# A change to a kernel

A Trainium2 kernel in raw Bass. Each change is traced through the code before it is run; then its result is given, and at the end why.

## The inputs

From the reference program:

~~~python
D_MODEL = 1024
BATCH = 1
SEQ = 512
DEPTH = 1
GRID_W = 64
CTX_LEN = 256
HEAD_DIM = 64
ATT_W = D_MODEL // 2
NA_HEADS = ATT_W // HEAD_DIM
NA_ROWS_MAX = 8
NA_COLS = 16
NA_QCOLS = 16
SG_W = D_MODEL // 4
SG_GROUPS = 4
SG_CHUNK = 128
CV_W = D_MODEL // 4
CV_GROUPS = 4
CV_KERNEL = 31
MIX_W = ATT_W + SG_W + CV_W
N_IN = 3 * ATT_W + 2 * SG_W + 2 * CV_W
D_FF = 256 * ((8 * D_MODEL // 3 + 255) // 256)
FFN_KERNEL = 3
EPS = 1e-6
NEG_INF = -1e30
ATT_HEADS = 8
ATT_WIDTH = ATT_HEADS * HEAD_DIM
CONV_GROUPS = 8
CONV_WIDTH = D_MODEL - ATT_WIDTH
CONV_K = 3
FFN_CONV_K = 3
D_FF_2 = 2816
Q_BLOCK = 128
RMS_EPS = 1e-6
IN_COLS = 3 * ATT_WIDTH + 3 * CONV_WIDTH + 2 * D_MODEL
IN_SPLITS = (ATT_WIDTH, 2 * ATT_WIDTH, 3 * ATT_WIDTH,
             3 * ATT_WIDTH + CONV_WIDTH, 3 * ATT_WIDTH + 2 * CONV_WIDTH,
             3 * ATT_WIDTH + 3 * CONV_WIDTH, 3 * ATT_WIDTH + 3 * CONV_WIDTH + D_MODEL)
_drawn_inputs = setup_inputs
def setup_inputs(seed=0):
    out = dict(first_inputs(seed))
    for name, value in second_inputs(seed + 1).items():
        if name != "x":
            out[name + "_2"] = value
    return out
def setup_inputs(seed=0):
    import zlib
    import numpy as np
    out = dict(_drawn_inputs(seed))
    spreads = {}
    factors = {'norm1_g': 2.992,
     'na_rpb': 4.91,
     'sg_norm_g': 6.116,
     'sg_norm_b': 8.0,
     'sg_b': 3.152,
     'cv_b': 8.0,
     'cv_norm_g': 18.297,
     'cv_norm_b': 40.027,
     'ffn_conv_b': 21.477,
     'norm2_g': 6.006}
    for name, (base, spread) in spreads.items():
        noise = np.random.default_rng([zlib.crc32(name.encode()), seed]).standard_normal(out[name].shape)
        drawn = base * np.exp(spread * noise) if base else spread * noise
        out[name] = __import__('jax').numpy.asarray(drawn.astype(out[name].dtype))
    for name, factor in factors.items():
        out[name] = (out[name] * factor).astype(out[name].dtype)
    return out
~~~

## The kernel

This version passes the check below. Parts that the changes do not touch are left out, as marked.

~~~python
from contextlib import ExitStack
import numpy as np
import concourse.bass as bass
from concourse import mybir
from concourse.alu_op_type import AluOpType as ALU
F32 = mybir.dt.float32
F32R = mybir.dt.float32r
ACT = mybir.ActivationFunctionType
AX = mybir.AxisListType
P = 128
D = 1024
KC = D // P
# ... lines 13 to 40 left out
COLUMN_SIZES = [
    ("ada_b", 6 * KC), ("ada_b4", 4 * KC), ("norm1_g2", 2 * KC), ("norm2_g", KC), ("final_norm_g", KC),
# ... lines 43 to 71 left out
OUT_SPLIT = 5
# ... lines 73 to 80 left out
class Loads:
    def __init__(self, io):
        self.io, self.load, self.tile_load, self.where, self.first, self.n_rows = io, [], [], [], {}, EARLY_ROWS
    def row(self):
        self.load.append(("row", self.io["ada_rows"][self.n_rows, :, :], SLOT, self.n_rows))
        self.n_rows += 1
    def tile(self, group, src, n, k0, count):
        self.first.setdefault(group, len(self.tile_load))
        self.tile_load.append(len(self.load))
        self.where.append((k0, count, n))
        self.load.append(("tile", src, n, len(self.tile_load) - 1))
    def block(self, group, name, o):
        w = self.io[name]
        at = 0
        for n in split_sizes(w.shape[2]):
            self.tile(group, w[o, :, at:at + n, :], n * P, at, n)
            at += n
    def wide(self, group, name, t):
        w = self.io[name]
        self.tile(group, w[t, :, :, :], w.shape[2] * w.shape[3], t * w.shape[2], w.shape[2])
def load_order(io):
    l = Loads(io)
    for t in range(KC // 2):
        l.wide("v", "w_v", t)
    for group, name, o in (
            ("g0", "w_cv", 1), ("a0", "w_cv", 0), ("k0", "w_k", 0), ("q0", "w_q", 0), ("g1", "w_cv", 3), ("a1", "w_cv", 2),
            ("k1", "w_k", 1), ("q1", "w_q", 1), ("v0", "w_sg_v", 0), ("v1", "w_sg_v", 1), ("k2", "w_k", 2), ("q2", "w_q", 2),
            ("u0", "w_sg_u", 0), ("u1", "w_sg_u", 1), ("k3", "w_k", 3), ("q3", "w_q", 3)):
        l.block(group, name, o)
        if "k1" in l.first and group != "k3":
            l.row()
# ... lines 112 to 121 stand in the diff
        l.block("up", "w_ffn_up", f)
        l.block("up", "w_ffn_up", FC + f)
        if l.n_rows < 4 * KC and f >= 2:
            l.row()
    for o in range(KC):
        l.block("down", "w_ffn_down", o)
    for o in range(2 * AC):
        l.block("qk2", "w_qk2", o)
    for t in range(4):
        l.wide("v2", "w_v2", t)
    for kind, *of in BETWEEN:
        if kind == "conv":
            l.block("between", "w_conv3", 3 * of[0] + of[1])
        else:
            l.block("between", "w_gates2", of[0])
    for o in range(KC):
        l.block("merge", "w_gates2", KC + o)
        l.block("merge", "w_att2", o)
        l.block("merge", "w_convb2", o)
    for o in range(KC):
        l.block("out2", "w_out2", o)
# ... lines 143 to 149 left out
def mixer_order(first):
# ... lines 151 to 178 left out
    for o in range(OUT_SPLIT):
# ... lines 180 to 225 left out
def two_blocks(nc, io, out):
    with ExitStack() as whole:
        def sb(stack, name, shape, dt=F32):
            return stack.enter_context(nc.sbuf_tensor(name, shape, dt))
        def semaphore(name):
            return whole.enter_context(nc.semaphore(name))
        x = sb(whole, "x_res", [P, KC, T])
        h_hi = sb(whole, "h_hi", [P, KC, T], F32R)
# ... lines 234 to 237 left out
        mod = sb(whole, "mod", [P, 6 * KC])
        gain = sb(whole, "gain", [P, KC])
        squares = sb(whole, "squares", [P, 2, T])
        normed = sb(whole, "normed", [P, 2, T])
        exact = sb(whole, "exact", [P, 2, T])
# ... lines 243 to 320 left out
        def cols_of(name):
            at, n = COLUMNS[name]
            return cols[:, at:at + n]
# ... lines 324 to 333 left out
        probs, probs_t = (squares, normed), (exact, probs_more)
# ... lines 335 to 344 left out
        loads = load_order(io)
        W = loads.first
        N_TILES = len(loads.tile_load)
# ... lines 348 to 356 left out
        row_load = [i for i, entry in enumerate(loads.load) if entry[0] == "row"]
        MIXER, STEPS = mixer_order(W), stick_order()
        s_c, s_cols, s_consts, s_crow, s_xc, s_sg_small, s_vmid, s_out = (
            semaphore(f"in_{n}") for n in ("c", "cols", "consts", "crow", "xc", "sg_small", "vmid", "out"))
# ... lines 361 to 366 left out
        s_used = semaphore("tile_used")
# ... lines 368 to 382 left out
        class NormSems:
            def __init__(self, at, **others):
                self.square, self.add, self.sum, self.root, self.factor, self.spread = (
                    Count(*of) for of in zip(norm_sems[at], norm_base[at]))
                for i, (n, counted) in enumerate(NORM_COUNTS.items()):
# ... lines 388 to 402 left out
        h_ctx.plain, h_ctx.exact, h_ctx.hi, h_ctx.lo = (Count(semaphore(f"context_{n}"), 0) for n in ("plain", "exact", "hi", "lo"))
        s_factor, s_factor_ctx, s_xn, s_mods, s_gains, s_mod = (
            semaphore(n) for n in ("factor", "factor_ctx", "x_normed", "mods", "gains", "mod"))
        s_cv_gate, s_cv_in, s_tap_v = (semaphore(n) for n in ("cv_gate", "cv_in", "tap_v"))
        s_gelu_v, s_gelu_u, s_sg_turned, s_sg_copied, s_sg_centred, s_sg_root, s_sg_ready, s_sg_mixed, s_sg_done = (
            semaphore(n) for n in ("gelu_v", "gelu_u", "sg_turned", "sg_copied", "sg_centred", "sg_root", "sg_ready",
                                   "sg_mixed", "sg_done"))
        s_k_sum, s_k, s_v_sum, s_v, s_q = (semaphore(n) for n in ("k_sum", "k", "v_sum", "v", "q"))
        s_scores, s_max, s_exp, s_recip, s_probs, s_over, s_copied, s_values = (
            semaphore(n) for n in ("scores", "max", "exp", "recip", "probs", "over", "copied", "values"))
        s_gmean, s_gsquare, s_gcentred, s_groot, s_gfactor, s_gspread, s_gnorm, s_cv_out = (
            semaphore(n) for n in ("g_mean", "g_square", "g_centred", "g_root", "g_factor", "g_spread", "g_norm", "cv_out"))
        s_att, s_mix_hi, s_mix_lo, s_x1, s_late = (semaphore(n) for n in ("att", "mix_hi", "mix_lo", "x1", "late_out"))
        s_up_centre, s_up_conv, s_up_silu, s_up_act, s_a_hi, s_a_lo = (
            semaphore(n) for n in ("up_centre", "up_conv", "up_silu", "up_act", "a_hi", "a_lo"))
        s_x1f, s_x1n, s_down_half = semaphore("x1_ffn"), semaphore("x1_normed"), Count(s_late, OUT_SPLIT + 1)
        s_out2_half = Count(s_late, OUT_SPLIT + 2)
        s_minus, s_qk2, s_v2_sum, s_v2 = (semaphore(n) for n in ("minus", "qk2", "v2_sum", "v2"))
        s_zsum, s_third, s_zabs, s_zexp, s_zln, s_spf, s_sp, s_zall, s_zexpw, s_zval, s_gate_raw = (
            semaphore(f"stick_{n}") for n in ("scores", "third", "abs", "exp", "ln", "softplus", "sp", "sums", "weights", "values", "gate"))
        s_cc, s_ccx, s_cc_centre, s_ccb, s_cnv_hi, s_cnv_lo, s_att_hi, s_att_lo = (
            semaphore(n) for n in ("cc", "ccx", "cc_centre", "ccb", "cnv_hi", "cnv_lo", "att_hi", "att_lo"))
        s_gate_a, s_gate_c, s_ga, s_gc, s_m_sum, s_m_hi, s_m_lo = (
            semaphore(n) for n in ("gate_a", "gate_c", "gated_a", "gated_c", "merged", "m_hi", "m_lo"))
        s_y, s_yn, s_x2_v = (semaphore(n) for n in ("y", "y_normed", "x2_v"))
        s_x1_total, s_cross, s_cross_add, s_x2_total = (semaphore(n) for n in ("x1_total", "cross", "cross_add", "x2_total"))
        s_up2_centre, s_up2_conv, s_up2_gelu, s_up2_act, s_a2_hi, s_a2_lo = (
            Count(sem, FC) for sem in (s_up_centre, s_up_conv, s_up_silu, s_up_act, s_a_hi, s_a_lo))
        s_y2_half, s_last, s_last_sq, s_last_add, s_last_sum, s_last_root, s_last_f, s_last_spread = (
            semaphore(n) for n in ("y2_half", "last", "last_square", "last_add", "last_sum", "last_root", "last_factor",
                                   "last_spread"))
        s_y2, s_yn2, s_x3 = Count(s_y, OUT_UNITS), Count(s_yn, 2 * KC), Count(s_x2_v, 2 * KC)
        STICK_PARTS = (slice(0, 2), slice(2, STICK))
        def stick_place(n, j):
            return {0: (n, 0), 1: (2 + n, 0), 2: (4, n * 2 * P), 3: (2 + n, 3 * P)}[j]
        def stick_columns(n, j, t=None):
            b, at = stick_place(n, j)
            return b, slice(at + ((j if t is None else t) - j) * P, at + (TT - j) * P)
        VALUES_BANK, BETWEEN_BANKS = STICK, NORM_BANKS
# ... lines 442 to 448 stand in the diff
        TAP_PRODUCTS = 124
        PAIRS = [(c, b) for c in range(AC) for b in range(CBLK)]
        def last_two_bank(n, half):
            return 2 * half + n
        def piece(half, k):
            i = KC * half + k
            return normed[:, i // 2 % 2, HALVES[i % 2]]
        OUTPUT_UNITS = [(o, slice(0, T)) for o in range(KC - 3)] + [(o, HALVES[half]) for half in range(2) for o in range(KC - 3, KC)]
        Y_SQUARES, CROSS, SCALED_SQUARES = range(3)
        totals = [exact[:, 0, :], products[:, 0, :], products[:, 1, :]]
        parts_of = [exact[:, 1, :], products[:, 2, :], products[:, 3, :]]
        def added_before(u):
            return sum(1 for v in range(1, u) if OUTPUT_UNITS[v][0] < KC - 1)
        def early_at(i):
            slot = EARLY_SLOTS[i]
            return early[:, slot, :, :], (s_early[slot], 16 * EARLY_SLOTS[:i + 1].count(slot))
        def tensor_program(e):
            freed = {}
            def free(b):
                if b in freed:
                    e.wait_ge(*freed[b])
# ... lines 470 to 476 left out
            def linear_steps(t, n_tiles, b, src_hi, src_lo, ready=None, need=None):
                for i in range(n_tiles):
                    k0, count, _ = loads.where[t + i]
# ... lines 480 to 494 left out
            def side_by_side(t, banks, src_hi, src_lo, ready, need=None):
                parts = [tile_of(t + i) for i in range(2)]
                k0, count, _ = loads.where[t]
# ... lines 498 to 506 left out
            def half_steps(t, b, half, src_hi, src_lo, at=0, order=range(KC), ready=None, need=None, done=None):
                hi, lo = tile_of(t)
                tok = HALVES[half]
                for j, k in enumerate(order):
# ... lines 511 to 578 left out
            def values_high(k, banks, src, ready):
# ... lines 580 to 584 left out
                for n, b in enumerate(banks):
# ... lines 586 to 589 left out
                for n, b in enumerate(banks):
                    e.matmul(bank[b][:, :], src[:, k, n * P:(n + 1) * P], lo[:, w], start=False, stop=False)
            def values_low(k, banks, src, ready):
# ... lines 593 to 595 left out
                for n, b in enumerate(banks):
# ... lines 597 to 625 left out
            norm_sum(n_ctx, k_ctx[:, 0, :], squares[:, 0, 0:CTX], CT)
# ... lines 627 to 672 left out
            def out_product(o, t, j, b, chunks):
                hi, lo = tile_of(t)
                if j == 0:
                    free(b)
                e.wait_ge(s_mix_lo, j + 1)
                k, w = OUT_ORDER[j], slice(j * P, (j + 1) * P)
                done = product(bank[b][:, :], hi[:, w], lo[:, w], h_hi[:, k, :], h_lo[:, k, :], j == 0, j == chunks - 1)
                if j == chunks - 1:
                    done.then_inc(s_used, 1)
            def scores(i):
# ... lines 683 to 688 left out
                for n, part in enumerate((low, high)):
                    e.matmul(bank[n][:, 0:ROWS * SPAN], q_loc[part, c, b * P:(b + 1) * P], k_loc[part, c, span], start=True, stop=True)
                for n, part in enumerate((low, high)):
# ... lines 692 to 703 left out
            def weighted(i):
# ... lines 705 to 713 left out
                for s, v in enumerate(values):
                    for n, part in enumerate((low, high)):
# ... lines 716 to 720 left out
                if b == CBLK - 1:
                    freed[ob] = (s_att, c + 1) if c < 2 else (s_mix_lo, KC - AC + c + 1)
# ... lines 723 to 757 left out
            def group_spread(c, b):
                free(b)
                e.wait_ge(s_gfactor, 1)
                for t in range(TT):
                    for g, part in enumerate((low, high)):
# ... lines 763 to 767 left out
            for kind, *of in MIXER:
                if kind == "scores":
                    scores(*of)
                elif kind == "turn":
                    turn_over(*of)
                elif kind == "values":
                    weighted(*of)
                elif kind == "product":
                    own_product(*of)
                elif kind == "context":
                    context_product(*of)
                elif kind == "sg_turn":
                    gate_turned(*of)
                elif kind == "sg_mix":
                    gate_mixed(*of)
                elif kind == "mean":
                    group_mean(*of)
                elif kind == "group_square":
                    group_squares(of[1])
                elif kind == "group_spread":
                    group_spread(*of)
                elif kind == "out":
                    o, t, j, b, last = of
# ... lines 791 to 806 stand in the diff
                e.wait_ge(*n_two.add.at(KC - 1 + 2 * half))
                sum_over_partitions(b, exact[:, 0, tok], NT, True, True).then_inc(n_two.sum.sem, 1)
            def second_spread(half):
                b, at = NORM_BANKS[half], NT * half
                e.wait_ge(*n_two.factor.at(half + 1))
                spread(b, rstd[:, at:at + NT], NT).then_inc(n_two.spread.sem, 1)
                freed[b] = h_two.plain.at(KC * (half + 1))
            for n, o in enumerate(LAST_TWO):
                half_linear(W["full1"] + n, last_two_bank(n, 0), 0, h_hi, h_lo, order=OUT_ORDER, done=s_late)
                freed[last_two_bank(n, 0)] = (s_x1, 2 * OUT_SPLIT + 2 + n)
            for n, o in enumerate(LAST_TWO):
                steps = half_steps(W["full1"] + n, last_two_bank(n, 1), 1, h_hi, h_lo, order=OUT_ORDER, done=s_used)
                for j, _ in enumerate(steps):
                    if (n, j) == (0, 5):
                        second_sum(0)
                    elif (n, j) == (1, 0):
                        second_spread(0)
                freed[last_two_bank(n, 1)] = (s_x1, 2 * OUT_SPLIT + 4 + n)
            def second_ready(half, k):
                return h_two.lo.chunk(KC * half + k)
            turn = UP_TURN
            tiles, places = [W["up"] + n for n in range(3)], [(turn + n) % 6 for n in range(3)]
# ... lines 829 to 843 left out
            def down_half(half):
                b, tok = (turn + half) % 6, HALVES[half]
                free(b)
                for t in range(W["down"] + 3 * (KC - 1), W["down"] + 3 * KC):
                    k0, count, _ = loads.where[t]
# ... lines 849 to 898 left out
            for i in range(4):
                k0, count, _ = loads.where[W["v2"] + i]
                hi, lo = tile_of(W["v2"] + i)
                for t, b in enumerate(v_banks):
# ... lines 903 to 911 left out
            for t, b in enumerate(v_banks):
# ... lines 913 to 944 left out
            def stick_sums(c):
                every = slice(0, T)
                e.wait_ge(s_sp, 4 * c + 2)
                for b in (0, 1):
                    add_up(b, every, tri, b, every)
                e.wait_ge(s_sp, 4 * c + 4)
                for b in (2, 3, 4):
                    add_up(b, every, tri, b, every)
# ... lines 953 to 960 left out
            def stick_values(c):
# ... lines 962 to 964 left out
                for j in range(TT):
                    for n, part in enumerate((low, high)):
# ... lines 967 to 1019 left out
            def output_spreads(half):
# ... lines 1021 to 1023 left out
                for n, norm in enumerate((n_post, n_four)):
# ... lines 1025 to 1028 left out
            for u in range(KC - 3, OUT_UNITS):
                o, half = (u, 0) if u < KC else (u - 3, 1)
                b = (turn + o) % 6
                for j, _ in enumerate(half_steps(W["out2"] + o, b, half, m_hi, m_lo, done=s_used if half else s_late)):
# ... lines 1033 to 1060 left out
            def last_product(half, i):
                t = W["down2"] + 3 * o + i
                k0, count, _ = loads.where[t]
# ... lines 1064 to 1074 left out
            def last_sums(half):
# ... lines 1076 to 1080 left out
                sum_over_partitions(b, squares[:, half, 0:HALF], NT, False, True).then_inc(s_last_sum, 1)
# ... lines 1082 to 1095 left out
        def scalar_program(e):
            kept = 0
            def prepare(upto):
                nonlocal kept
                for t in range(kept, min(upto, N_TILES)):
                    i, n = loads.tile_load[t], loads.where[t][2]
                    e.wait_ge(s_raw[i % RAW], 16 * (i // RAW + 1))
                    (hi, _), last = kept_at(t)
                    if last >= 0:
                        e.wait_ge(s_used, last + 1)
                    e.activation(hi[:, 0:n], raw[:, i % RAW, 0:n], ACT.Copy).then_inc(s_hi, 1)
                kept = max(kept, upto)
# ... lines 1108 to 1138 left out
            for k in range(KC):
                e.wait_ge(s_x[k // 2], 16)
                square(n_one, k, x[:, k, :], exact[:, 0, :], squares[:, (k - 1) % 2, :])
# ... lines 1142 to 1145 left out
            prepare(1)
            modulated(0)
            modulated(1)
            prepare(2)
            e.wait_ge(s_xc, 16)
            for k in range(KC):
                if k == 5:
                    modulated(2)
                square(n_ctx, k, xc[:, k, :], k_ctx[:, 0, :], squares[:, (k - 1) % 2, 0:CTX])
            modulated(3)
            root(n_ctx, CT)
            prepare(3)
# ... lines 1158 to 1168 left out
            prepare(4)
# ... lines 1170 to 1175 left out
            prepare(W["g0"] + 2)
# ... lines 1177 to 1195 left out
            prepare(W["g0"] + 3)
# ... lines 1197 to 1224 left out
            def after_product(group, t, b):
# ... lines 1226 to 1241 left out
                prepare(t + 4)
# ... lines 1243 to 1255 left out
            for kind, *of in MIXER:
# ... lines 1257 to 1269 left out
                elif kind == "product":
# ... lines 1271 to 1275 left out
                    if (group, last) == ("q3", True):
                        for n, src in enumerate((q_loc[:, 0, :], q_loc[:, 1, :], sg_out[:, 0, :], sg_out[:, 1, :])):
# ... lines 1278 to 1282 left out
                elif kind == "context":
                    group, t, j, b, last = of
                    if last:
                        take_context_keys(int(group[1]), t, b)
                        prepare(t + 4)
# ... lines 1288 to 1296 left out
                elif kind == "group_spread":
                    c, b = of
                    e.wait_ge(s_gnorm, c + 1)
                    e.activation(cv_acc[:, c, :], cv_acc[:, c, :], ACT.Silu, scale=col("cv_norm_g", c),
                                 bias=col("cv_norm_b", c)).then_inc(s_cv_out, 1)
                    e.wait_ge(s_cv_out, c + 1)
                    split_hi(cv_acc[:, c, :], h_hi[:, AC + SC + c, :], s_mix_hi)
                elif kind == "out":
                    o, t, j, b, last = of
                    if last:
                        prepare(t + 4)
            def x1_square(n, count, src, dst):
                e.wait_ge(s_x1, count)
                if n >= 3:
                    e.wait_ge(*n_two.add.at(min(n, KC - 1) - 2))
                e.activation(dst, src, ACT.Square).then_inc(n_two.square.sem, 1)
            def second_root(half):
                at = NT * half
                e.wait_ge(*n_two.sum.at(half + 1))
                e.activation(std[:, at:at + NT], bank[NORM_BANKS[half]][:, 0:NT], ACT.Sqrt, scale=1.0 / D,
                             bias=col("eps")).then_inc(n_two.root.sem, 1)
            def second_hi(half, k):
# ... lines 1319 to 1329 stand in the diff
                x1_square(KC - 2 + n, 2 * OUT_SPLIT + 2 + n, x[:, o, HALVES[0]], squares[:, 1 - n, HALVES[0]])
            second_root(0)
            prepare(W["up"] + 2)
            x1_square(KC, 2 * OUT_SPLIT + 4, x[:, LAST_TWO[0], HALVES[1]], squares[:, 1, HALVES[1]])
            e.wait_ge(s_mod, 2)
            for k in range(3):
                second_hi(0, k)
            x1_square(KC + 1, 2 * OUT_SPLIT + 5, x[:, LAST_TWO[1], HALVES[1]], squares[:, 0, HALVES[1]])
            for k in range(3, 6):
                second_hi(0, k)
            second_root(1)
            e.preload_act_table(ACT.Silu)
            prepare(W["up"] + 3)
            for k in range(6, KC):
                second_hi(0, k)
            for k in range(KC):
                second_hi(1, k)
            for f in range(FC):
                prepare(W["up"] + 2 * f + 4)
                e.wait_ge(s_used, W["up"] + 2 * f + 1)
                if f >= 2:
                    e.wait_ge(s_a_lo, f - 1)
# ... lines 1352 to 1358 left out
                prepare(W["up"] + 2 * f + 5)
            e.preload_act_table(ACT.Sqrt)
            def third_square(half):
# ... lines 1362 to 1364 left out
                e.activation(squares[:, 1, tok], x[:, KC - 1, tok], ACT.Square, scale=both_gains[:, KC - 1:KC]).then_inc(n_three.square.sem, 1)
                e.wait_ge(*n_final.add.at(KC - 2))
                e.activation(squares[:, 0, tok], x[:, KC - 1, tok], ACT.Square).then_inc(n_final.square.sem, 1)
# ... lines 1368 to 1375 left out
            for o in range(KC - 1):
                prepare(min(W["down"] + 3 * o + 5, W["qk2"]))
                if o == 0:
                    e.wait_ge(s_mod, 5)
# ... lines 1380 to 1382 left out
                square(n_final, o, x[:, o, :], exact[:, 0, :], squares[:, 0, :], 1)
                square(n_three, o, x[:, o, :], exact[:, 1, :], squares[:, 1, :], 1, both_gains[:, o:o + 1])
            prepare(W["qk2"])
# ... lines 1386 to 1388 left out
            for k in range(KC):
                third_hi(0, k)
                if k == 1:
                    prepare(W["qk2"] + 1)
                elif k == 2:
                    prepare(W["qk2"] + 2)
                elif k == 3:
                    third_square(1)
                elif k == 4:
                    prepare(W["qk2"] + 3)
# ... lines 1399 to 1408 left out
            for c in range(2 * AC):
                prepare(W["qk2"] + c + 3)
# ... lines 1411 to 1416 left out
            prepare(W["v2"] + 6)
# ... lines 1418 to 1425 left out
            def stick_scores(c):
                for n, part in enumerate(STICK_PARTS):
# ... lines 1428 to 1433 left out
                for n, part in enumerate(STICK_PARTS):
# ... lines 1435 to 1445 left out
            def between(i):
                t, b = W["between"] + i, BETWEEN_BANKS[i % 2]
                kind, c, *n = BETWEEN[i]
                prepare(t + 3)
# ... lines 1450 to 1474 left out
            for o in range(KC):
                t, u, y = W["merge"] + 3 * o, gates[:, o, :], exact[:, o % 2, :]
                prepare(t + 5)
# ... lines 1478 to 1483 left out
                prepare(t + 6)
# ... lines 1485 to 1512 left out
            prepare(W["out2"] + 5)
            for o in range(KC - 3):
                prepare(W["out2"] + (7, 9, 11, 12, 13)[o])
                e.wait_ge(s_used, W["out2"] + o + 1)
                output_unit(o)
            prepare(W["up2"] + UP_HALVES + 1)
# ... lines 1519 to 1543 left out
            for f in range(FC):
                prepare(W["up2"] + ((7, 9)[f] if f < 2 else 2 * f + 4))
                u, y = normed[:, f % 2, :], exact[:, f % 2, :]
                b = [(turn + 2 * f + n) % 6 for n in range(2)]
                for n, (dst, w) in enumerate(((u, 3 * f + 2), (y, 3 * (FC + f) + 2))):
# ... lines 1549 to 1552 left out
                    if n == 0:
                        prepare(W["up2"] + max(2 * f + 4, 8))
# ... lines 1555 to 1560 left out
            for o in range(KC - 1):
                prepare(W["down2"] + 3 * o + 5)
# ... lines 1563 to 1566 left out
                e.activation(squares[:, (o - 1) % 2, :] if o else exact[:, 0, :], b, ACT.Square).then_inc(s_last_sq, 1)
                e.activation(y2_buf[:, o, :], b, ACT.Copy, scale=col("norm_ffn_post_2", o)).then_inc(s_y2.sem, 1)
            prepare(N_TILES)
            turn = (turn + KC - 1) % 6
            for half in range(2):
# ... lines 1572 to 1577 left out
                e.activation(squares[:, half, 0:HALF], b, ACT.Square).then_inc(s_last_sq, 1)
# ... lines 1579 to 1582 left out
        def vector_program(e):
            kept = own = taps = rows_done = 0
            def low(upto):
                nonlocal kept
                for t in range(kept, min(upto, N_TILES)):
                    i, n, (hi, lo) = loads.tile_load[t], loads.where[t][2], kept_at(t)[0]
# ... lines 1589 to 1606 left out
            def row(w):
                nonlocal rows_done
                e.wait_ge(s_silu_row, 1)
                e.tensor_tensor_reduce(out=w, in0=w, in1=silu_row[:, :], scale=1.0, scalar=0.0, op0=ALU.mult, op1=ALU.add,
# ... lines 1611 to 1617 left out
            def rows(before):
                while rows_done < 4 * KC and row_load[rows_done - EARLY_ROWS] < before:
                    i = row_load[rows_done - EARLY_ROWS]
                    e.wait_ge(s_raw[i % RAW], 16 * (i // RAW + 1))
                    row(raw[:, i % RAW, :])
            def modulation_ready(first, count):
                e.wait_ge(s_row, KC * (first + count - 2))
                at = slice(KC * first, KC * (first + count))
                e.tensor_tensor(mod[:, at], mod_raw[:, KC * (first - 2):KC * (first + count - 2)], cols_of("ada_b")[:, at],
                                ALU.add).then_inc(s_mod, 1)
            def tap(n):
                nonlocal taps
                for i in range(taps, min(taps + n, CC * TAPS)):
                    c, k = i // TAPS, i % TAPS
                    src, acc = cv_in[:, c, k:k + T], cv_acc[:, c, :]
                    if k == 0:
                        e.wait_ge(s_cv_in, c + 1)
                        e.wait_ge(s_pads, 2)
                        e.tensor_scalar(acc, src, col("cv_w", i), col("cv_b", c), ALU.mult, ALU.add).then_inc(s_tap_v, 1)
                    else:
                        e.wait_ge(s_tap_v, i)
                        e.scalar_tensor_tensor(out=acc, in0=src, scalar=col("cv_w", i), in1=acc, op0=ALU.mult,
                                               op1=ALU.add).then_inc(s_tap_v, 1)
                taps = min(taps + n, CC * TAPS)
            def before(src, y, w, shift):
                return e.scalar_tensor_tensor(out=y[:, shift:T], in0=src[:, 0:T - shift], scalar=w, in1=y[:, shift:T],
                                              op0=ALU.mult, op1=ALU.add)
            def after_tile(t):
                low(t + 4)
                rows(loads.tile_load[t + 3])
# ... lines 1648 to 1654 left out
            def gains_of(quarter):
# ... lines 1656 to 1658 left out
                e.tensor_tensor(mods[:, k:k + 2, :].rearrange("p k n -> p (k n)"), bank[7][:, 0:8], cols_of("ada_b4")[:, 4 * k:4 * k + 8],
                                ALU.add).then_inc(s_mods, 1)
                e.wait_ge(s_mods, quarter + 1)
                e.scalar_tensor_tensor(out=gains[:, k:k + 2, :], in0=mods[:, k:k + 2, 2:4], scalar=1.0,
                                       in1=cols_of("norm1_g2")[:, 2 * k:2 * k + 4].rearrange("p (k n) -> p k n", n=2), op0=ALU.add,
                                       op1=ALU.mult).then_inc(s_gains, 1)
            def normed_x(k):
                e.wait_ge(s_factor, 1)
                e.tensor_tensor(x_normed(k), x[:, k, :], factor, ALU.mult).then_inc(s_xn, 1)
# ... lines 1668 to 1672 left out
            def normed_context(k):
                e.wait_ge(s_factor_ctx, 1)
                e.tensor_tensor(xc[:, k, :], xc[:, k, :], factor_ctx, ALU.mult).then_inc(h_ctx.plain.sem, 1)
# ... lines 1676 to 1681 left out
            for k in range(1, KC):
                add(n_one, k, exact[:, 0, :], squares[:, (k - 1) % 2, :])
# ... lines 1684 to 1693 left out
            for k in range(1, 3):
                add(n_ctx, k, k_ctx[:, 0, :], squares[:, (k - 1) % 2, 0:CTX])
# ... lines 1696 to 1698 left out
            for k in range(3, 5):
                add(n_ctx, k, k_ctx[:, 0, :], squares[:, (k - 1) % 2, 0:CTX])
            normed_x(4)
            modulated_lo(2)
            for k in range(5, KC - 1):
                add(n_ctx, k, k_ctx[:, 0, :], squares[:, (k - 1) % 2, 0:CTX])
# ... lines 1705 to 1757 left out
            def gated_input(c, t, b):
# ... lines 1759 to 1761 left out
                e.tensor_tensor(rows_of(dst), grid_of(bank[b][:, :]), rows_of(dst), ALU.mult).then_inc(s_cv_in, 1)
            def gate_centred():
                e.wait_ge(s_sg_copied, TT)
                step(e.tensor_scalar(means, sums, 1.0 / SG, None, ALU.mult))
# ... lines 1766 to 1768 left out
            def gate_normed():
# ... lines 1770 to 1772 left out
                for t in range(TT):
                    v = sg_v[:, t, :]
                    then()
                    step(e.scalar_tensor_tensor(out=v, in0=v, scalar=sg_factors[:, t:t + 1], in1=sg_norm_g, op0=ALU.mult, op1=ALU.mult))
                    then()
                    e.tensor_tensor(v, v, sg_norm_b, ALU.add).then_inc(s_sg_ready, 1)
            def gate_mixed(c, b):
# ... lines 1780 to 1784 left out
                e.tensor_tensor(sg_out[:, c, :], bank[b][:, :], sg_out[:, c, :], ALU.mult).then_inc(s_sg_done, 1)
            def mixed_lo(n, src):
                e.wait_ge(s_mix_hi, n + 1)
                e.tensor_tensor(h_lo[:, OUT_ORDER[n], :], src, h_hi[:, OUT_ORDER[n], :].bitcast(F32), ALU.subtract).then_inc(s_mix_lo, 1)
            def attended_lo(i):
                c, b = PAIRS[i]
                if c >= 2 and b == CBLK - 1:
                    e.wait_ge(s_mix_hi, KC - AC + c + 1)
                    e.tensor_tensor(rows_of(h_lo[:, c, :]), grid_of(bank[4 + c % 2][:, :]), rows_of(h_hi[:, c, :].bitcast(F32)),
                                    ALU.subtract).then_inc(s_mix_lo, 1)
            def add_gated(b, o, gate, done, tok=slice(0, T)):
                e.scalar_tensor_tensor(out=x[:, o, tok], in0=bank[b][:, 0:tok.stop - tok.start], scalar=mod[:, gate + o:gate + o + 1],
                                       in1=x[:, o, tok], op0=ALU.mult, op1=ALU.add).then_inc(done, 1)
            after_tile(W["g0"] - 1)
            products = 0
            for kind, *of in MIXER:
# ... lines 1801 to 1809 left out
                elif kind in ("product", "context"):
# ... lines 1811 to 1816 left out
                    if last and (kind == "context" or group[0] != "k"):
                        after_tile(t)
# ... lines 1819 to 1822 left out
                    elif (group, j) == ("q2", 1):
                        modulation_ready(2, 1)
# ... lines 1825 to 1827 left out
                        mixed_lo(2, sg_out[:, 0, :])
                        mixed_lo(3, sg_out[:, 1, :])
                elif kind == "sg_mix":
                    gate_mixed(*of)
                elif kind == "mean":
                    c, b = of
                    e.wait_ge(s_gmean, c + 1)
                    e.tensor_tensor(cv_acc[:, c, :], cv_acc[:, c, :], bank[b][:, :], ALU.subtract).then_inc(s_gcentred, 1)
                elif kind == "group_square":
                    e.wait_ge(s_groot, 1)
                    e.reciprocal(group_factor[:, :], group_std[:, :]).then_inc(s_gfactor, 1)
                elif kind == "group_spread":
                    c, b = of
                    e.wait_ge(s_gspread, c + 1)
                    e.tensor_tensor(cv_acc[:, c, :], cv_acc[:, c, :], bank[b][:, :], ALU.mult).then_inc(s_gnorm, 1)
                elif kind == "out":
                    o, t, j, b, last = of
                    if (o, j) == (0, 1):
                        mixed_lo(4, cv_acc[:, 0, :])
                        mixed_lo(5, cv_acc[:, 1, :])
                    if last:
# ... lines 1849 to 1855 stand in the diff
                    e.wait_ge(*n_two.add.at(n - 1))
                e.tensor_tensor(exact[:, 0, tok], exact[:, 0, tok], squares[:, slot, tok], ALU.add).then_inc(n_two.add.sem, 1)
            def add_last_two(n, half):
                if half:
                    e.wait_ge(s_used, W["full1"] + n + 1)
                else:
                    e.wait_ge(s_late, OUT_SPLIT + n)
                add_gated(last_two_bank(n, half), LAST_TWO[n], 2 * KC, s_x1, HALVES[half])
            def second_factor(half):
                at = NT * half
                e.wait_ge(*n_two.root.at(half + 1))
                e.reciprocal(rstd[:, at:at + NT], std[:, at:at + NT]).then_inc(n_two.factor.sem, 1)
            def second_plain(half, k):
                i = KC * half + k
                if k == 0:
                    e.wait_ge(*n_two.spread.at(half + 1))
                if i >= 4:
                    e.wait_ge(*h_two.lo.at(i - 3))
                e.scalar_tensor_tensor(out=piece(half, k), in0=x[:, k, HALVES[half]], scalar=gain[:, k:k + 1],
                                       in1=bank[NORM_BANKS[half]][:, 0:HALF], op0=ALU.mult, op1=ALU.mult).then_inc(h_two.plain.sem, 1)
            def second_lo(half, k):
                tok = HALVES[half]
                e.wait_ge(*h_two.hi.at(KC * half + k + 1))
# ... lines 1879 to 1887 stand in the diff
                else:
# ... lines 1889 to 1903 stand in the diff
            add_squares(KC - 1, HALVES[0], 0, KC)
            second_factor(0)
            low(W["up"] + 1)
            add_last_two(0, 1)
            low(W["up"] + 2)
            e.wait_ge(s_mod, 3)
            second_plain(0, 0)
            add_squares(KC, HALVES[1], 1, KC + 1)
            for k in range(1, KC):
                second_plain(0, k)
                second_lo(0, k - 1)
                if k == 2:
                    add_last_two(1, 1)
                elif k == 3:
                    add_squares(KC + 1, HALVES[1], 0, KC + 2)
                elif k == 6:
                    second_factor(1)
            low(W["up"] + 3)
            second_lo(0, KC - 1)
            for k in range(KC):
                second_plain(1, k)
# ... lines 1925 to 1928 left out
            for f in range(FC):
# ... lines 1930 to 1933 left out
                e.scalar_tensor_tensor(out=y[:, 0:T - 1], in0=bank[b][:, 1:T], scalar=col("ffn_conv_w", 3 * f + 2),
                                       in1=y[:, 0:T - 1], op0=ALU.mult, op1=ALU.add).then_inc(s_up_conv, 1)
                e.wait_ge(s_up_silu, f + 1)
                e.wait_ge(s_used, W["up"] + 2 * f + 2)
                e.tensor_tensor(y, bank[(b + 1) % 6][:, :], y, ALU.mult).then_inc(s_up_act, 1)
# ... lines 1939 to 1941 left out
                if f < FC - 1:
                    rows(loads.tile_load[W["up"] + 2 * f + 5])
            modulation_ready(5, 1)
            g = cols_of("final_norm_g")
            e.tensor_tensor(both_gains[:, :], g, g, ALU.mult).then_inc(s_mod, 1)
            turn = (UP_TURN + 2 * FC) % 6
            for o in range(KC - 1):
                low(min(W["down"] + 3 * o + 5, W["qk2"]))
                e.wait_ge(s_mod, 4)
                e.wait_ge(s_used, W["down"] + 3 * o + 3)
                add_gated((turn + o) % 6, o, 5 * KC, s_x1f)
                if o >= 2:
                    add(n_final, o - 1, exact[:, 0, :], squares[:, 0, :])
                    add(n_three, o - 1, exact[:, 1, :], squares[:, 1, :])
            turn = (turn + KC - 1) % 6
            def add_third(half):
# ... lines 1958 to 1961 left out
                add_gated((turn + half) % 6, KC - 1, 5 * KC, s_x1f, HALVES[half])
            def add_third_squares(half):
# ... lines 1964 to 1966 left out
                e.tensor_tensor(exact[:, 1, tok], exact[:, 1, tok], squares[:, 1, tok], ALU.add).then_inc(n_three.add.sem, 1)
# ... lines 1968 to 1971 left out
            def third_plain(half, k):
# ... lines 1973 to 1977 left out
                e.scalar_tensor_tensor(out=piece(half, k), in0=x[:, k, HALVES[half]], scalar=gain[:, k:k + 1],
                                       in1=bank[NORM_BANKS[half]][:, 0:HALF], op0=ALU.mult, op1=ALU.mult).then_inc(h_three.plain.sem, 1)
# ... lines 1980 to 1983 left out
            e.tensor_tensor(gain[:, :], cols_of("final_norm_g"), cols_of("norm_mix_pre_2"), ALU.mult).then_inc(s_mod, 1)
            low(W["qk2"])
            add(n_final, KC - 2, exact[:, 0, :], squares[:, 0, :])
            add(n_three, KC - 2, exact[:, 1, :], squares[:, 1, :])
# ... lines 1988 to 1990 left out
            e.wait_ge(s_mod, 6)
# ... lines 1992 to 2013 left out
            e.tensor_tensor(exact[:, 0, :], exact[:, 0, :], squares[:, 0, :], ALU.add).then_inc(n_final.add.sem, 1)
# ... lines 2015 to 2017 left out
            step(e.tensor_tensor(x_total[:, :], rstd[:, n_final.at:n_final.at + TT], std[:, n_three.at:n_three.at + TT], ALU.mult))
            then()
            e.tensor_tensor(x_total[:, :], x_total[:, :], x_total[:, :], ALU.mult).then_inc(s_x1_total, 1)
            low(W["qk2"] + 6)
            e.wait_ge(*n_final.spread.at(1))
            for k in range(KC):
                e.scalar_tensor_tensor(out=x[:, k, :], in0=x[:, k, :], scalar=col("final_norm_g", k), in1=bank[n_final.bank][:, :],
                                       op0=ALU.mult, op1=ALU.mult).then_inc(s_x1n, 1)
# ... lines 2026 to 2030 left out
            def stick_scores(c):
                for n, part in enumerate(STICK_PARTS):
# ... lines 2033 to 2044 left out
            def between(i):
# ... lines 2046 to 2049 left out
                if kind == "conv" and n[0] == 1:
                    e.wait_ge(s_cc, c + 1)
                    e.wait_ge(s_used, t + 1)
                    e.tensor_tensor(u, bank[b][:, :], u, ALU.mult).then_inc(s_ccx, 1)
# ... lines 2054 to 2057 left out
                elif kind == "conv" and n[0] == 2:
                    e.wait_ge(s_used, t + 1)
                    then()
                    e.tensor_tensor(y, bank[b][:, :], y, ALU.mult).then_inc(s_ccb, 1)
# ... lines 2062 to 2072 left out
            for o in range(KC):
# ... lines 2074 to 2077 left out
                e.tensor_tensor(u, bank[(turn + 3 * o + 1) % 6][:, :], u, ALU.mult).then_inc(s_ga, 1)
                e.wait_ge(s_gate_c, o + 1)
                e.wait_ge(s_used, t + 3)
                e.tensor_tensor(y, bank[(turn + 3 * o + 2) % 6][:, :], y, ALU.mult).then_inc(s_gc, 1)
# ... lines 2082 to 2088 left out
            def cross(u):
# ... lines 2090 to 2093 left out
                e.tensor_tensor((parts_of if u else totals)[CROSS][:, tok], x[:, o, tok], y_buf[:, o, tok], ALU.mult).then_inc(s_cross, 1)
# ... lines 2095 to 2110 left out
            def fourth_total(half):
# ... lines 2112 to 2116 left out
                step(e.tensor_tensor(v, sums[:, SCALED_SQUARES * NT:SCALED_SQUARES * NT + NT], f, ALU.mult))
                then()
                step(e.scalar_tensor_tensor(out=v, in0=sums[:, CROSS * NT:CROSS * NT + NT], scalar=2.0, in1=v, op0=ALU.mult, op1=ALU.add))
                then()
                step(e.tensor_tensor(v, v, f, ALU.mult))
                then()
                e.wait_ge(s_x1_total, 1)
                step(e.scalar_tensor_tensor(out=v, in0=v, scalar=1.0 / D, in1=x_total[:, tokens], op0=ALU.mult, op1=ALU.add))
# ... lines 2125 to 2130 left out
            def added_y(half, k):
# ... lines 2132 to 2136 left out
                e.tensor_tensor(y_buf[:, k, tok], y_buf[:, k, tok], bank[NORM_BANKS[half]][:, 0:HALF], ALU.mult).then_inc(s_yn, 1)
                e.wait_ge(s_yn, i + 1)
                e.tensor_tensor(x[:, k, tok], x[:, k, tok], y_buf[:, k, tok], ALU.add).then_inc(s_x2_v, 1)
            def fourth_plain(half, k):
# ... lines 2141 to 2144 left out
                e.scalar_tensor_tensor(out=piece(half, k), in0=x[:, k, HALVES[half]], scalar=col("norm_ffn_pre_2", k),
                                       in1=bank[NORM_BANKS[half]][:, HALF:T], op0=ALU.mult, op1=ALU.mult).then_inc(h_four.plain.sem, 1)
# ... lines 2147 to 2191 left out
            for f in range(FC):
                u, y = normed[:, f % 2, :], exact[:, f % 2, :]
                for n, dst in enumerate((u, y)):
# ... lines 2195 to 2202 left out
                e.tensor_tensor(u, u, y, ALU.mult).then_inc(s_up2_act.sem, 1)
# ... lines 2204 to 2207 left out
            def last_add(k):
# ... lines 2209 to 2211 left out
                e.tensor_tensor(exact[:, 0, :], exact[:, 0, :], squares[:, (k - 1) % 2, :], ALU.add).then_inc(s_last_add, 1)
# ... lines 2213 to 2219 left out
            for half in range(2):
# ... lines 2221 to 2227 left out
                for k in range(0, KC, 2):
                    y, into, i = y2_buf[:, k:k + 2, tok], x[:, k:k + 2, tok], KC // 2 * half + k // 2
                    e.tensor_tensor(y, y, factors, ALU.mult).then_inc(s_yn2.sem, 1)
                    e.wait_ge(*s_yn2.at(i + 1))
                    e.tensor_tensor(into, into, y, ALU.add).then_inc(s_x3.sem, 1)
        def gpsimd_program(e):
            def bias(c):
                e.dma_start(biased[:, c % 2, :, :, :, :, :], io["bias"][c, :, :, :, :, :, :]).then_inc(s_bias[c % 2], 16)
# ... lines 2236 to 2242 left out
            e.dma_start(sg_small[:, :], io["sg_small"]).then_inc(s_sg_small, 16)
# ... lines 2244 to 2246 left out
        def sync_program(e):
            def load(first, beyond):
                for i in range(first, beyond):
                    if i >= RAW:
                        kind, _, _, n = loads.load[i - RAW]
# ... lines 2252 to 2255 left out
                    _, src, n, _ = loads.load[i]
# ... lines 2257 to 2260 left out
            def load_early(first, beyond):
                for i in range(first, beyond):
# ... lines 2263 to 2267 left out
                    if i < ADA_TILES:
                        e.dma_start(tiles, io["ada_turned"][i, :, :, :]).then_inc(there, 16)
                    else:
                        n = 2 * (i - ADA_TILES)
                        e.dma_start(tiles, io["ada_rows"][n:n + 2, :, :].rearrange("t p n -> p t n")).then_inc(there, 16)
            def load_x(i):
                e.dma_start(x[:, 2 * i:2 * i + 2, :], io["x"][:, 2 * i:2 * i + 2, :]).then_inc(s_x[i], 16)
            e.dma_start(silu_c[:, :, :], io["c_cols"]).then_inc(s_c, 16)
            for i in range(KC // 2):
                load_x(i)
            e.dma_start(consts[:, :], io["consts"]).then_inc(s_consts, 16)
            e.dma_start(cols[:, :], io["cols"]).then_inc(s_cols, 16)
# ... lines 2280 to 2283 left out
            e.dma_start(xc[:, :, :], io["ctx"]).then_inc(s_xc, 16)
# ... lines 2285 to 2287 left out
            e.dma_start(silu_row[:, :], io["c_row"]).then_inc(s_crow, 16)
# ... lines 2289 to 2295 left out
            load(6, len(loads.load))
# ... lines 2297 to 2344 left out
def laid_out(i):
# ... lines 2346 to 2348 left out
    small = {
        "ada_b": columns(i["ada_b"][0]),
        "ada_b4": np.repeat(columns(i["ada_b"][0])[:, :2 * KC].reshape(P, 2, KC).transpose(0, 2, 1), 2, axis=2).reshape(P, -1),
        "norm1_g2": np.repeat(columns(i["norm1_g"][0]), 2, axis=1), "norm2_g": columns(i["norm2_g"][0]),
# ... lines 2353 to 2369 left out
    arrays = {
# ... lines 2371 to 2382 left out
        "w_out": w_out, "w_out_last": w_out[:OUT_SPLIT, :, KC - 1, :].transpose(1, 0, 2).reshape(P, -1),
# ... lines 2384 to 2391 left out
def kernel(**inputs):
# ... lines 2393 to 2396 left out
    io = {name: nc.dram_tensor(f"in_{name}", a.shape, mybir.dt.from_np(a.dtype), kind="ExternalInput").ap()
          for name, a in arrays.items()}
    out = nc.dram_tensor("out_x", (P, KC, T), F32, kind="ExternalOutput").ap()
    two_blocks(nc, io, out)
# ... lines 2401 to 2403 left out
~~~

## The check

Each version is built for the chip and then run in the instruction-level simulator with its race detector on. The run must end, and the outputs must be finite and agree with the reference within bounds. A version can fail by a data race, a semaphore race, a deadlock, NaN or inf, wrong values, a read of memory that it has not written, or a refusal by the build. The simulator fills memory that was never written with NaN and refuses most reads of bytes that still belong to an earlier tile.

## Change 1, to the kernel above

~~~diff
--- before.py
+++ after.py
@@ -112,10 +112,10 @@
     for o in range(OUT_SPLIT):
         l.tile("out", io["w_out"][o, :, 0:KC - 1, :], (KC - 1) * P, 0, KC - 1)
         l.row()
+    l.tile("last", io["w_out_last"][:, :], OUT_SPLIT * P, 0, OUT_SPLIT)
     l.block("full0", "w_out", OUT_SPLIT)
     while l.n_rows < ROWS_BEFORE_NORM2:
         l.row()
-    l.tile("last", io["w_out_last"][:, :], OUT_SPLIT * P, 0, OUT_SPLIT)
     for o in range(OUT_SPLIT + 1, KC):
         l.block("full1", "w_out", o)
     for f in range(FC):
@@ -442,7 +442,7 @@
         HALF = T // 2
         HALVES = [slice(0, HALF), slice(HALF, T)]
         NT = TT // 2
-        FINAL_ORDER = (OUT_SPLIT, *range(OUT_SPLIT))
+        FULL_BEFORE_LAST = 4
         ADA_BANKS = (4, 5, 4, NORM_BANKS[0])
         LATE_BANKS = (1, 2, 3, 4, 5)
         LAST_TWO = (OUT_SPLIT + 1, OUT_SPLIT + 2)
@@ -791,16 +791,19 @@
                     out_product(o, t, j, b, KC - 1)
                     if last:
                         freed[b] = (s_x1, o + 1)
-            for j in range(KC):
+            for j in range(FULL_BEFORE_LAST):
                 out_product(OUT_SPLIT, W["full0"], j, 0, KC)
-            freed[0] = (s_x1, OUT_SPLIT + 1)
             for o in range(OUT_SPLIT):
                 hi, lo = tile_of(W["last"])
                 b, w, k = LATE_BANKS[o], slice(o * P, (o + 1) * P), OUT_ORDER[KC - 1]
                 free(b)
+                e.wait_ge(s_mix_lo, KC)
                 done = product(bank[b][:, :], hi[:, w], lo[:, w], h_hi[:, k, :], h_lo[:, k, :], True, True)
                 done.then_inc(s_late if o < OUT_SPLIT - 1 else s_used, 1)
-                freed[b] = (s_x1, OUT_SPLIT + 2 + o)
+                freed[b] = (s_x1, OUT_SPLIT + 1 + o)
+            for j in range(FULL_BEFORE_LAST, KC):
+                out_product(OUT_SPLIT, W["full0"], j, 0, KC)
+            freed[0] = (s_x1, 2 * OUT_SPLIT + 1)
             def second_sum(half):
                 b, tok = NORM_BANKS[half], HALVES[half]
                 free(b)
@@ -1319,11 +1322,11 @@
                 e.wait_ge(*h_two.plain.at(KC * half + k + 1))
                 e.activation(h_hi[:, k, HALVES[half]], piece(half, k), ACT.Identity,
                              bias=mod[:, 3 * KC + k:3 * KC + k + 1]).then_inc(h_two.hi.sem, 1)
-            prepare(W["full0"] + 3)
+            prepare(W["last"] + 3)
             e.preload_act_table(ACT.Sqrt)
-            for n, o in enumerate(FINAL_ORDER):
-                x1_square(n, OUT_SPLIT + n + 1, x[:, o, :], squares[:, (n - 1) % 2, :] if n else exact[:, 0, :])
-                if n == 0:
+            for o in range(OUT_SPLIT + 1):
+                x1_square(o, OUT_SPLIT + o + 1, x[:, o, :], squares[:, (o - 1) % 2, :] if o else exact[:, 0, :])
+                if o == 1:
                     prepare(W["full1"] + 2)
             prepare(W["up"] + 1)
             for n, o in enumerate(LAST_TWO):
@@ -1849,7 +1852,10 @@
                         e.wait_ge(s_mod, 1)
                         e.wait_ge(s_used, t + 1)
                         add_gated(b, o, 2 * KC, s_x1)
-                        after_tile(t)
+                        if o < OUT_SPLIT - 1:
+                            after_tile(t)
+                        if o == OUT_SPLIT - 2:
+                            rows(loads.tile_load[W["full1"]])
             def add_squares(n, tok, slot, count):
                 e.wait_ge(*n_two.square.at(count))
                 if n > 1:
@@ -1879,9 +1885,11 @@
                 e.scalar_tensor_tensor(out=h_lo[:, k, tok], in0=piece(half, k), scalar=mod[:, 3 * KC + k:3 * KC + k + 1],
                                        in1=h_hi[:, k, tok].bitcast(F32), op0=ALU.add, op1=ALU.subtract).then_inc(h_two.lo.sem, 1)
             every = slice(0, T)
-            e.wait_ge(s_used, W["full0"] + 1)
-            add_gated(0, OUT_SPLIT, 2 * KC, s_x1, every)
             low(W["full1"] + 1)
+            modulation_ready(3, 2)
+            e.wait_ge(s_mod, 2)
+            e.scalar_tensor_tensor(out=gain[:, :], in0=mod[:, 4 * KC:5 * KC], scalar=1.0, in1=cols_of("norm2_g"), op0=ALU.add,
+                                   op1=ALU.mult).then_inc(s_mod, 1)
             for o in range(OUT_SPLIT):
                 if o < OUT_SPLIT - 1:
                     e.wait_ge(s_late, o + 1)
@@ -1889,15 +1897,14 @@
                     e.wait_ge(s_used, W["last"] + 1)
                 e.wait_ge(s_x1, o + 1)
                 add_gated(LATE_BANKS[o], o, 2 * KC, s_x1, every)
-                if o == 0:
+                if o >= 2:
+                    add_squares(o - 1, every, o % 2, o)
+                if o == 2:
                     low(W["full1"] + 2)
-                else:
-                    add_squares(o, every, (o - 1) % 2, o + 1)
+            add_squares(OUT_SPLIT - 1, every, OUT_SPLIT % 2, OUT_SPLIT)
+            e.wait_ge(s_used, W["full0"] + 1)
+            add_gated(0, OUT_SPLIT, 2 * KC, s_x1, every)
             add_squares(OUT_SPLIT, every, (OUT_SPLIT - 1) % 2, OUT_SPLIT + 1)
-            modulation_ready(3, 2)
-            e.wait_ge(s_mod, 2)
-            e.scalar_tensor_tensor(out=gain[:, :], in0=mod[:, 4 * KC:5 * KC], scalar=1.0, in1=cols_of("norm2_g"), op0=ALU.add,
-                                   op1=ALU.mult).then_inc(s_mod, 1)
             add_last_two(0, 0)
             add_squares(KC - 2, HALVES[0], 1, KC - 1)
             add_last_two(1, 0)
~~~

### Trace

1. The hunks in order.
 - Load order: tile "last" moves ahead of "full0" and its rows.
 - Constants: `FINAL_ORDER` goes and `FULL_BEFORE_LAST = 4` arrives.
 - Tensor: chunks 0..3 of full0 go into bank 0, then five late products into banks 1..5, then chunks 4..7. It adds a wait on `s_mix_lo` and renumbers `freed` on `s_x1`.
 - Scalar: `prepare(W["last"] + 3)`; the squares run in order 0..5; the full1 prepare moves to o == 1.
 - Vector "out": `after_tile` only for o < 4, and an extra `rows(...)` at o == 3.
 - Vector tail: modulation and gain move first, the late adds precede the full0 add, and slots and counts change.

2. Tile numbers. Let out tiles be 0..4, relative to W["out"]. Before the change full0 = 5 and last = 6; now last = 5 and full0 = 6. full1 is 7 and 8 in both, and up starts at 9. `s_used` is a count of tiles, so releases must come in tile order. The tensor queue issues out 0..4 (count 5), late product 4 with `s_used` (6), then full0 chunk 7 (7). `e.wait_ge(s_used, W["last"] + 1)` is 6 and `e.wait_ge(s_used, W["full0"] + 1)` is 7. The Trainium skill's tensor engine page states that matmuls complete in program order, so each count names its own tile.

3. Does the bank 0 group survive the interruption? `out_product` passes `j == 0` and `j == chunks - 1`, with chunks KC in both calls, so start comes only at j = 0 and stop only at j = 7. `free(b)` runs at j == 0 only. The late products, each started and stopped, go to banks 1..5. The Trainium skill's PSUM page limits the clearing of written-bits to the bank written, so bank 0 keeps its bits and the sum continues.

4. The late product reads `h_hi[:, k, :]` and `h_lo[:, k, :]` with k = OUT_ORDER[7]. Formerly full0's j = 7 wait preceded it. Now only j = 3 precedes, a wait of 4, and the out products reach 7. The new `e.wait_ge(s_mix_lo, KC)` requires 8. `attended_lo` writes the last attention chunk and increments `s_mix_lo`, after waiting for `s_mix_hi` at KC - AC + c + 1 = 8, so both halves are ready. The wait is met inside the mixer loop of vector, which needs nothing from the late products. Closed.

5. Values of `s_x1`. Vector: out 0..4 gives 1..5, late 0..4 gives 6..10, full0 gives 11, and the last two in half 0 give 12 and 13. Tensor: `freed[b] = (s_x1, OUT_SPLIT + 1 + o)` is 6..10, `freed[0]` is 11, and the unchanged `2 * OUT_SPLIT + 2 + n` is 12 and 13. half_linear for full1 takes bank 0 after 11 and bank 1 after at least 6. Banks 2 and 3 in half 1 wait for 7 and 8. All match the add that reads each bank.

6. `s_late`: late 0..3 give 1..4, and the full1 halves give 5 and 6. Vector waits o + 1 and then `OUT_SPLIT + n` = 5, 6. The total of 6 agrees with `Count(s_late, OUT_SPLIT + 1)` starting after it.

7. Scalar squares.
 - o = 0: waits `s_x1` 6 and writes exact[:, 0].
 - o = 1: 7, slot 0.
 - o = 2: 8, slot 1.
 - o = 3: 9 and add 1, slot 0.
 - o = 4: 10 and add 2, slot 1.
 - o = 5: 11 and add 3, slot 0.
 - Then n = 6: 12 and add 4, slot 1; n = 7: 13 and add 5, slot 0.

8. Vector adds.
 - Trip o = 2: `add_squares(1, every, 0, 2)`, square 2, which is slot 0.
 - Trip 3: (2, slot 1, count 3). Trip 4: (3, slot 0, count 4).
 - After the loop: (4, slot 5 % 2 = 1, count 5), then the full0 add, then (5, slot 0, count 6).
 - The unchanged tail is (6, slot 1, count 7), then (7, slot 0, count 8).
 Each slot is the one its square wrote, and the overwrite of slot 0 by o = 3 waits for add 1, of slot 1 by o = 4 for add 2, and so on. No chunk is missed or counted twice.

9. Could squares and adds wait on each other? Vector in trip 2 has posted `s_x1` 8 and waits square 2, which needs 7. In trip 3 it has posted 9 and waits square 3, which needs 8. Before the full0 add it waits square 5, which needs 10 and add 2; add 2 was issued in trip 3. Square 6 needs 11, already posted. No cycle.

10. Scalar's `prepare(W["full1"] + 2)` sits between squares 2 and 3. It may wait for a slot's former tile. Whatever the ring size (`kept_at` is left out), such a tile can be at latest last or full0 in any workable ring. Do those depend on vector's tail? The late products free banks whose entries come from the mixer; chunks 4..7 of full0 call no `free`. Tensor therefore finishes tiles 5 and 6 without any late add. Vector's `low(W["full1"] + 2)` in trip 2 rests on the same fact. No cycle here either.

11. Are tiles there for the first half of full0? Scalar at out 3 runs prepare(3 + 4), tiles through 6; at out 4, through 7, equal to `prepare(W["last"] + 3)` = 8 as a bound. Vector at o = 3 runs low(7), tiles through 6. Then `low(W["full1"] + 1)` has bound 8, what the skipped `after_tile` at o = 4 would have given. Both halves of full0 and last exist before tensor asks.

12. Rows. The skipped `after_tile(4)` would have called rows(tile_load[7]), which is tile_load[full1]. The new call at o = 3 gives that same bound, one trip earlier. Can it hang? The row loads sit behind last and full0 in the raw ring; vector has already read them through low(7), and scalar reads them at out 3. Neither waits for out 4's add as far as the printed lines show; the sync waits are left out. So `s_row` reaches the same count for `modulation_ready(3, 2)`, which waits KC * 3 = 24.

13. Moved modulation. `modulation_ready` writes mod 24..39 and raises `s_mod` to 2, and the gain raises it to 3 after the wait for 2. The adds that follow read mod 16..23, disjoint from those columns. Scalar's bias reads mod 24..31 after `s_mod` 2, and `second_plain` reads gain after 3. Nothing between old and new place increments `s_mod`.

14. exact and squares served as attention probabilities. Square 1 now needs only `s_x1` 6, not full0's end. That add waited `s_late` 1, which completes after every mixer matmul, and PE order covers their reads. h_hi is rewritten by `second_hi` only after sums that follow full1's half 0, beyond full0's second half. Closed.

15. Late add on x[:, o]: `e.wait_ge(s_x1, o + 1)` orders it after the out add of the same chunk. The full0 add touches x[:, 5] alone. Operand shapes and engines are unchanged, and no printed line still uses `FINAL_ORDER`.

16. Weighing. Every renumbered count agrees with its increment. The riskiest new access is the late product's read of the last h chunk with only four chunks of full0 before it, closed by `e.wait_ge(s_mix_lo, KC)`. The residue lies in the left-out sync waits and ring sizes, against which no printed line speaks. The forecast is a pass.

Verdict before the run: it passes the check (chance of passing: 88 in 100).

### Result

The version passed the check. It also gave the right result on a Trainium2 chip.

## Why change 1 passed

A near version failed with a data race:

~~~text
RaceCondition: Single-core race (core 0)
WRITE(h_hi) without proper synchronization with prior op READ(h_hi) which is PE instruction #1203, but this WRITE is only synchronized with PE instructions through #1185.
Prior Instruction I-1835 :  PE Matmult out=[dt.float32@banks_set+1024:[[4096, 128], [1, 512]]] in=[dt.float32r@h_hi_set+1536:[[4096, 128], [1, 512]], dt.float32r@w_hi_set+1152:[[3072, 128], [1, 128]]] start_tensor_calc=False stop_tensor_calc=True tile_size=(128, 128) tile_position=(0, 0)  update:S[late_out]++1
[cut]
~~~

From that version to this one:

~~~diff
--- before.py
+++ after.py
@@ -798,4 +798,5 @@
                 b, w, k = LATE_BANKS[o], slice(o * P, (o + 1) * P), OUT_ORDER[KC - 1]
                 free(b)
+                e.wait_ge(s_mix_lo, KC)
                 done = product(bank[b][:, :], hi[:, w], lo[:, w], h_hi[:, k, :], h_lo[:, k, :], True, True)
                 done.then_inc(s_late if o < OUT_SPLIT - 1 else s_used, 1)
~~~

The risk lies in the third hunk. Each late product reads `h_hi[:, k, :]` and `h_lo[:, k, :]` with `k = OUT_ORDER[KC - 1]`, the last chunk the mixer finishes. In the kernel before the change all eight chunks of full0 came first, and the wait `e.wait_ge(s_mix_lo, j + 1)` at j = 7 asked for 8. Now only j = 0..3 precede, and the out products stop at 7. `e.wait_ge(s_mix_lo, KC)` asks for 8 again; `attended_lo` makes that increment only after `s_mix_hi` 8, so both halves are written.

The near version differs by that one line. Its message names PE #1203, a read of h_hi+1536, which is chunk 3 (1536 / 512), weight offset 1152 = 1024 + 128 and bank 1024 / 512 = 2, with `late_out` incremented: the late product o = 1. The write is known only as synchronised through #1185. It is likely the mixer's write of chunk 3, left out of the print, landing after a late product had already read it. The rule comes from the message and the code: a read must be ordered with the write of its bytes.

The trace in hindsight. The forecast was right. Step 4 decided it: it compared the waits of 4 and 7 with the required 8 and closed the read on the line whose absence raced. Recounted: `s_x1` runs 1..5, 6..10, 11, 12, 13; `s_late` reaches 6; squares and adds pair by slot; `modulation_ready(3, 2)` waits 24. Steps 10 and 12 rested partly on left-out ring sizes and sync waits; the pass settles those doubts for this build, and the chip run gave the right result.

To carry over. When products are moved ahead of part of an accumulation whose per-chunk waits used to precede them, list the highest semaphore value still waited for before each moved read and compare it with the count that its chunk needs.
